# A change to a kernel

A Trainium2 kernel in Tile. Each change is traced through the code before it is run; then its result is given, and at the end why.

## The inputs

From the reference program:

~~~python
D_MODEL = 2048
BATCH = 1
SEQ = 256
DEPTH = 2
N_MIXERS = 3
ROPE_THETA = 500000.0
ROPE_FRACTION = 4
Q_BLOCK = 128
NORM_EPS = 1e-6
ADA_CHUNKS = 6
FFN_HIDDEN = -(-8 * D_MODEL // (3 * 256)) * 256
DA_HEADS = D_MODEL // 128
DA_QK_DIM = 64
DA_V_DIM = 2 * DA_QK_DIM
DA_Q_COLS = DA_HEADS * 2 * DA_QK_DIM
DA_IN = 2 * DA_Q_COLS + DA_HEADS * DA_V_DIM
SSD_INNER = 2 * D_MODEL
SSD_HEAD_DIM = 64
SSD_HEADS = SSD_INNER // SSD_HEAD_DIM
SSD_GROUPS = 8
SSD_HPG = SSD_HEADS // SSD_GROUPS
SSD_STATE = 128
SSD_CONV = 4
SSD_CHUNK = 128
SSD_CONV_DIM = SSD_INNER + 2 * SSD_GROUPS * SSD_STATE
SSD_IN = SSD_INNER + SSD_CONV_DIM + SSD_HEADS
SA_HEADS = D_MODEL // 128
SA_KV_HEADS = 4
SA_HEAD_DIM = 128
SA_REP = SA_HEADS // SA_KV_HEADS
IDX_HEADS = 16
IDX_DIM = 64
TOPK_MAX = 256
SA_IN = SA_HEADS * SA_HEAD_DIM + 2 * SA_KV_HEADS * SA_HEAD_DIM + IDX_HEADS * IDX_DIM + IDX_DIM + IDX_HEADS
kernel_name = 'hybrid_diffattn_ssd_dsa_block'
~~~

The reference program's inputs, by name, type and shape:

~~~text
x: float32 [1, 256, 2048]
c: float32 [1, 2048]
positions: int32 [1, 256]
norm1_g: float32 [2, 2048]
norm2_g: float32 [2, 2048]
ada_w: float32 [2, 2048, 12288]
ada_b: float32 [2, 12288]
ffn_w_gate_up: float32 [2, 2048, 11264]
ffn_w_down: float32 [2, 5632, 2048]
da_w_in: float32 [1, 2048, 6144]
da_w_out: float32 [1, 2048, 2048]
da_q_norm_g: float32 [1, 64]
da_k_norm_g: float32 [1, 64]
da_lambda_q1: float32 [1, 64]
da_lambda_k1: float32 [1, 64]
da_lambda_q2: float32 [1, 64]
da_lambda_k2: float32 [1, 64]
da_subln_g: float32 [1, 128]
ssd_w_in: float32 [1, 2048, 10304]
ssd_conv_w: float32 [1, 4, 6144]
ssd_conv_b: float32 [1, 6144]
ssd_dt_bias: float32 [1, 64]
ssd_a_log: float32 [1, 64]
ssd_d_skip: float32 [1, 64]
ssd_norm_g: float32 [1, 4096]
ssd_w_out: float32 [1, 4096, 2048]
sa_w_in: float32 [0, 2048, 4176]
sa_w_out: float32 [0, 2048, 2048]
sa_q_norm_g: float32 [0, 128]
sa_k_norm_g: float32 [0, 128]
sa_idx_k_norm_g: float32 [0, 64]
~~~

## The kernel

This version passes the check below. Parts that the changes do not touch are left out, as marked.

~~~python
import math
from collections import deque
from contextlib import ExitStack
import concourse.bass as bass
import concourse.tile as tile
from concourse import mybir
from concourse.bass_isa import ReduceOp
from concourse.masks import make_identity
from concourse._compat import with_exitstack
F32 = mybir.dt.float32
F32R = mybir.dt.float32r
BF16 = mybir.dt.bfloat16
I32 = mybir.dt.int32
AF = mybir.ActivationFunctionType
ALU = mybir.AluOpType
AX = mybir.AxisListType
PSUM = bass.MemoryType.PSUM
D = 2048
T = 256
F = 5632
EPS = 1e-6
NEG = -1.0e30
INV_FREQ = [1.0, 0.1939227432012558, 0.03760603070259094, 0.007292664609849453,
            0.0014142135623842478, 0.00027424818836152554, 5.3182957344688475e-05,
            1.0313385246263351e-05]
LAMBDA_INIT = 0.8 - 0.6 * math.exp(-0.3 * 0)
RAW_BUFS = 7
W_BUFS = 4
RIPE = 1
PACE = 2
N_EARLY = 8
EPI = 2
METER = 2000.0
def two_pi_parts():
    r = 2.0 * math.pi
    c1 = math.floor(r * 512.0) / 512.0
    r -= c1
    c2 = math.floor(r * 2.0 ** 21) / 2.0 ** 21
    r -= c2
    c3 = math.floor(r * 2.0 ** 33) / 2.0 ** 33
    return c1, c2, c3, r - c3
@with_exitstack
def block_kernel(ctx: ExitStack, tc: tile.TileContext, x, c, positions, norm1_g, norm2_g, ada_w, ada_b,
# ... lines 44 to 49 left out
        def __init__(self, engine, key, cost):
            self.engine, self.key, self.cost = engine, key, cost
        def __getattr__(self, name):
            fn = getattr(self.engine, name)
            def issue(dst, *a, **k):
                load[self.key] += self.cost(dst, a, k)
                return fn(dst, *a, **k)
            return issue
    def columns(ap):
        n = 1
        for d in ap.shape[1:]:
            n *= d
        return n
    pe = Metered(pe, "pe", lambda d, a, k: columns(d) * (0.42 if a and a[0].dtype == F32R else 0.84) + 3)
    dve = Metered(dve, "dve", lambda d, a, k: columns(d) * 1.04 + 65)
    const = ctx.enter_context(tc.tile_pool(name="const", bufs=1))
    rawp = ctx.enter_context(tc.tile_pool(name="rawp", bufs=RAW_BUFS))
    wp = ctx.enter_context(tc.tile_pool(name="wp", bufs=W_BUFS))
    actp = ctx.enter_context(tc.tile_pool(name="actp", bufs=8))
    rowp = ctx.enter_context(tc.tile_pool(name="rowp", bufs=1))
    t2 = ctx.enter_context(tc.tile_pool(name="t2", bufs=4))
    sm = ctx.enter_context(tc.tile_pool(name="sm", bufs=16))
    psum = ctx.enter_context(tc.tile_pool(name="psum", bufs=4, space=PSUM))
    ctx.enter_context(tc.manual_schedule())
    def bank(tag):
        return psum.tile([128, 512], F32, tag=tag, name=tag, bufs={"mm": 4, "wk": 3, "po": 1}[tag])
    def tmp(name="tmp"):
        return t2.tile([128, 512], F32, tag="t2", name=name)
    def small(n, name="sm"):
        return sm.tile([128, 8], F32, tag="sm", name=name)[:, :n]
    def bcast(ap1, n):
        return bass.AP(tensor=ap1.tensor, offset=ap1.offset, ap=[[0, 128], [1, n]])
    fifo = deque()
    lagging = []
    waiting = {"u": 0, "a": 0}
    limit = {"u": W_BUFS, "a": 4}
    jobs = deque()
    ripe = deque()
    ada = {"rate": 0.0, "acc": 0.0}
    free = {"wk": 3, "po": 1, "epi": EPI, "e0": 3, "e1": 1, "on": 1}
    def take(what, n=1):
        while free[what] < n:
            yield
        free[what] -= n
    def give(what, n=1):
        free[what] += n
    active = []
    pending = deque()
    gap = {"n": 0}
    hurry = []
    def step_all():
        for g in list(active):
            if next(g, StopIteration) is StopIteration:
                active.remove(g)
        gap["n"] -= 1
        if pending and gap["n"] <= 0 and pending[0][0]():
            _, g, n = pending.popleft()
            gap["n"] = n
            if next(g, StopIteration) is not StopIteration:
                active.append(g)
    def room():
        if not ada.get("metered"):
            return True
        if max(load["dve"] + 1200.0 * len(ripe), load["dma"]) > load["pe"] + ada["metered"]:
            return False
        return True
    def tick():
        while ripe and ripe[0][0] <= 0:
            ripe.popleft()[1]()
        for r in ripe:
            r[0] -= 1
        ada["acc"] = min(ada["acc"] + ada["rate"], 4.0)
        for k in ("dve", "dma"):
            load[k] = max(load[k], load["pe"] - 4000.0)
        while ada["acc"] >= 1.0 and jobs and room():
            jobs.popleft()()
            ada["acc"] -= 1.0
        if not jobs:
            ada["acc"] = 0.0
        step_all()
    def flush_jobs():
        while jobs or ripe:
            while ripe:
                ripe.popleft()[1]()
            if jobs:
                jobs.popleft()()
    def flush_steps():
        while active or pending:
            step_all()
    def step_until(gen):
        while gen in active:
            step_all()
    def pop():
        kind, fn = fifo.popleft()
        if kind == "c":
            fn()
            return
        if waiting["u"] <= 1:
            low_parts()
        done = fn()
        waiting[kind] -= 1 if done is None else done
        if kind == "u":
            tick()
    def flush():
        low_parts()
        while fifo:
            pop()
    def call(fn):
        fifo.append(("c", fn))
    def split_unit(w, row, col, n, p=wp):
        raw = rawp.tile([128, 2, 512], F32, tag="raw", name="raw")
        load["dma"] += 1460.0
        sp.dma_start(raw[:, :, :n], w[row:row + 256, col:col + n].rearrange("(a p) n -> p a n", p=128))
        wh = p.tile([128, 2, 512], F32R, tag="wh", name="wh", bufs=W_BUFS)
        wl = p.tile([128, 2, 512], F32R, tag="wl", name="wl", bufs=W_BUFS)
        act.copy(wh[:, :, :n], raw[:, :, :n])
        low_parts()
        lagging.append(lambda: dve.tensor_tensor(wl[:, :, :n], raw[:, :, :n], wh[:, :, :n].bitcast(F32),
                                                 op=ALU.subtract))
        return wh, wl
    def low_parts():
        while lagging:
            lagging.pop(0)()
    def push_unit(w, row, col, n, mm):
        while waiting["u"] >= limit["u"]:
            pop()
        u = split_unit(w, row, col, n)
        waiting["u"] += 1
        fifo.append(("u", lambda: mm(u)))
    def push_raw(w, row, col, fn):
        while waiting["a"] >= limit["a"]:
            pop()
        raw = rawp.tile([128, 2, 512], F32, tag="raw", name="raw")
        load["dma"] += 1460.0
        sp.dma_start(raw, w[row:row + 256, col:col + 512].rearrange("(a p) n -> p a n", p=128))
        waiting["a"] += 1
        fifo.append(("a", lambda: fn(raw)))
    def products(ps, hl, half, w, n, first, last):
        h, l = hl
        wh, wl = w
        for a in range(2):
            k = 2 * half + a
            pe.matmul(ps[:, :n], h[:, k, :], wh[:, a, :n], start=first and a == 0, stop=False)
            pe.matmul(ps[:, :n], h[:, k, :], wl[:, a, :n], start=False, stop=False)
            pe.matmul(ps[:, :n], l[:, k, :], wh[:, a, :n], start=False, stop=last and a == 1)
    class Banks:
        def __init__(self, tags=("mm", "mm")):
            self.tags = tags
            self.b = None
        def __call__(self):
            if self.b is None:
                self.b = [bank(t) for t in self.tags]
            return self.b
    tail = []
    def push_k4(bk, hq, w, row, col, n, first, last, keep=False, between=None):
        def run(u, half):
            def block(b):
                products(bk()[b], hq()[b], half, u, n, first and half == 0, last and half == 1)
            if keep:
                tail.append(block)
                return 0
            for b in range(2):
                block(b)
                if hurry and b == 0:
                    step_all()
            return 1
        for half in range(2):
            push_unit(w, row + half * 256, col, n, lambda u, half=half: run(u, half))
            if between and half == 0:
                between()
        if keep:
            low_parts()
    def split_act(src):
        h = actp.tile([128, 4, 128], F32R, tag="ah", name="ah")
        l = actp.tile([128, 4, 128], F32R, tag="al", name="al")
        act.copy(h, src)
        dve.tensor_tensor(l, src, h.bitcast(F32), op=ALU.subtract)
        return h, l
    ident = const.tile([128, 128], F32, name="ident")
    make_identity(nc, ident)
    class Columns:
        def __init__(self, groups):
            self.groups = groups
            self.st = rawp.tile([128, 8, 128], F32, tag="raw", name="stage")
            for i, (_, aps) in enumerate(groups):
                r = 0
                for a in aps:
                    pool.dma_start(self.st[r:r + a.shape[0], i, :], a)
                    r += a.shape[0]
        def finish(self, i):
            t = self.groups[i][0]
            n = t.shape[1]
            ps = bank("wk")
            pe.transpose(ps[:, :n], self.st[:n, i, :], ident[:n, :n])
            dve.tensor_copy(t, ps[:, :n])
    gcols = const.tile([128, 65], F32, name="gcols")
    bias_cols = [const.tile([128, 64], F32, name=f"bias{l}") for l in range(2)]
    bias_rows = ada_b.rearrange("l (v k p) -> l v k p", v=6, p=128)
    crows = rowp.tile([16, 128], F32, tag="acc", name="crows", bufs=2)
# ... lines 249 to 256 left out
    cT = const.tile([128, 16], F32, name="cT")
    act.activation(cT, ps[:, :16], AF.Silu)
    xt = [const.tile([128, D], F32, name=f"x_{b}") for b in range(2)]
    xq = [[xt[b][:, q * 512:(q + 1) * 512] for q in range(4)] for b in range(2)]
    ones = const.tile([128, 1], F32, name="ones")
    pool.memset(ones, 1.0)
    neghalf = const.tile([128, 16], F32, name="neghalf")
    pool.memset(neghalf, -0.5)
    c32 = const.tile([128, 1], F32, name="c32")
# ... lines 266 to 269 left out
    subc = const.tile([128, 1], F32, name="subc")
    def rstd_of(ss, n, count, name):
        v = small(n, name)
        pool.tensor_scalar(v, ss, 1.0 / count, EPS, op0=ALU.mult, op1=ALU.add)
        pool.tensor_tensor(v, v, neghalf[:, :n], op=ALU.pow)
        return v
    ssq = [[const.tile([128, 4], F32, name=f"ssq_{l}_{b}") for b in range(2)] for l in range(2)]
    def square_sum(src, dst):
        j = tmp("junk")
        act.activation(j, src, AF.Square, accum_out=dst)
    mods = {}
    def ada_job(layer, vec, finish, gate=False):
        st = {}
        last = 16 if gate else 15
        def unit(hf, k):
            def run():
                col = vec * D + hf * 1024
                raw = rawp.tile([128, 2, 512], F32, tag="raw", name="raw")
                rv = raw.rearrange("p a n -> p (a n)")
                load["dma"] += 1460.0
                if k == 16:
                    sp.dma_start(rv, bcast(ada_b[layer, col:col + 1024], 1024))
                else:
                    sp.dma_start(rv, ada_w[layer, k * 128:(k + 1) * 128, col:col + 1024])
                def use():
                    if k == 0:
                        st["acc"] = rowp.tile([128, 1024], F32, tag="acc", name="acc", bufs=2)
                        dve.tensor_scalar(st["acc"], rv, cT[:, 0:1], None, op0=ALU.mult)
                    else:
                        acc = st["acc"]
                        dve.scalar_tensor_tensor(acc, rv, 1.0 / 128.0 if k == 16 else cT[:, k:k + 1], acc,
                                                 op0=ALU.mult, op1=ALU.add)
                    if k == last:
                        acc = st["acc"]
                        ripe.append([1, lambda: finish(acc, hf)])
                ripe.append([RIPE, use])
            return run
        for hf in range(2):
            for k in range(last + 1):
                jobs.append(unit(hf, k))
    def to_cols(acc, finish):
        def steps():
            yield from take("wk")
            ps = bank("wk")
            for k in range(8):
                pe.matmul(ps[:, k:k + 1], acc[:, k * 128:(k + 1) * 128], ones, start=True, stop=True)
            yield
            finish(ps[:, :8])
            give("wk")
        active.append(steps())
    def fin_shift(key, bias):
        t = mods["T", key] = const.tile([128, 16], F32, name=f"sh{key}")
        def f(acc, hf):
            sl = slice(8 * hf, 8 * hf + 8)
            to_cols(acc, lambda ps: dve.tensor_tensor(t[:, sl], ps, bias[:, sl], op=ALU.add))
        return f
    def fin_scale(key, bias, g):
        t = mods["S", key] = const.tile([128, 16], F32, name=f"sc{key}")
        def f(acc, hf):
            sl = slice(8 * hf, 8 * hf + 8)
            def finish(ps):
                dve.tensor_tensor(t[:, sl], ps, bias[:, sl], op=ALU.add)
                dve.scalar_tensor_tensor(t[:, sl], t[:, sl], 1.0, g[:, sl], op0=ALU.add, op1=ALU.mult)
            to_cols(acc, finish)
        return f
    def fin_gate(key):
        def f(acc, hf):
            if hf == 0:
                mods["G", key] = rowp.tile([128, D], F32, tag="gate", name="gate")
            for i in range(2):
                o = hf * 1024 + i * 512
                pool.partition_all_reduce(mods["G", key][:, o:o + 512], acc[:, i * 512:(i + 1) * 512], 128,
                                          ReduceOp.add)
        return f
    class Norm:
        def __init__(self, par, S, Tm):
            self.par, self.S, self.Tm = par, S, Tm
            self.ps, self.r = {}, {}
            self.h = {q: [None, None] for q in range(4)}
        def rstd(self, b):
            s = small(1, "ssum")
            dve.tensor_reduce(s, ssq[self.par][b], axis=AX.X, op=ALU.add)
            self.r[b] = rstd_of(s, 1, D, "rstd")
        def scaled(self, b, q, on_dve=False):
            xn = tmp("xn")
            if on_dve:
                dve.tensor_scalar(xn, xq[b][q], self.r[b], None, op0=ALU.mult)
            else:
                act.mul(xn, xq[b][q], self.r[b])
            return xn
        def transposes(self, b, q, xn, tag="wk"):
            ps = bank(tag)
            for i in range(4):
                pe.transpose(ps[:, i * 128:(i + 1) * 128], xn[:, i * 128:(i + 1) * 128], ident)
            self.ps[b, q] = ps
        def finish(self, b, q, on_act=False, later=False):
            ps = self.ps.pop((b, q))
            hm = tmp("hm")
            h = actp.tile([128, 4, 128], F32R, tag="ah", name="ah")
            l = actp.tile([128, 4, 128], F32R, tag="al", name="al")
            hm3 = hm.rearrange("p (k t) -> p k t", k=4)
            for a in range(2):
                for i in (2 * a, 2 * a + 1):
                    k = 4 * q + i
                    o, p = hm3[:, i, :], ps[:, i * 128:(i + 1) * 128]
                    if on_act:
                        act.activation(o, p, AF.Identity, bias=self.Tm[:, k:k + 1], scale=self.S[:, k:k + 1])
                    else:
                        dve.tensor_scalar(o, p, self.S[:, k:k + 1], self.Tm[:, k:k + 1],
                                          op0=ALU.mult, op1=ALU.add)
            for a in range(2):
                k2 = slice(2 * a, 2 * a + 2)
                act.copy(h[:, k2, :], hm3[:, k2, :])
            self.h[q][b] = (h, l)
            def low():
                for a in range(2):
                    k2 = slice(2 * a, 2 * a + 2)
                    dve.tensor_tensor(l[:, k2, :], hm3[:, k2, :], h[:, k2, :].bitcast(F32), op=ALU.subtract)
            if later:
                return low
            low()
        def push(self, w, col, n, bk, after=None):
            for q in range(4):
                push_k4(bk, lambda q=q: self.h[q], w, q * 512, col, n, q == 0, q == 3)
                if after and q == 1:
                    call(after)
    def ahead_unit(end, i):
        w, col, n = end["next"]
        end.setdefault("xs", []).append(split_unit(w, i * 256, col, n, end["xp"]))
    def cross(end, norm, w, col, n, bk, leave):
        resid, xs = end["resid"], end["xs"]
        def first(b, q, halves=(0, 1)):
            for i in halves:
                products(bk()[b], norm.h[q][b], i, xs[2 * q + i], n, q == 0 and i == 0, False)
        flush()
        for t in tail:
            t(0)
        resid(0)
        norm.rstd(0)
        xn0, xn1 = norm.scaled(0, 0, True), norm.scaled(0, 1)
        for t in tail[:-1]:
            t(1)
        norm.transposes(0, 0, xn0)
        norm.transposes(0, 1, xn1)
        tail[-1](1)
        waiting["u"] -= len(tail)
        tail.clear()
        norm.finish(0, 0)
        low = norm.finish(0, 1, True, True)
        xn2 = norm.scaled(0, 2)
        resid(1)
        low()
        norm.rstd(1)
        xn = {}
        def scale():
            xn[0] = norm.scaled(1, 0, True)
            xn[1] = norm.scaled(1, 1)
        push_k4(bk, lambda: norm.h[2], w, 1024, col, n, False, False, between=scale)
        first(0, 0)
        norm.transposes(0, 2, xn2)
        first(0, 1, (0,))
        norm.transposes(1, 0, xn[0])
        norm.transposes(1, 1, xn[1], "po")
        first(0, 1, (1,))
        norm.finish(1, 0)
        low = norm.finish(1, 1, True, True)
        low2 = norm.finish(0, 2, False, True)
        low()
        low2()
        low_parts()
        xn2 = norm.scaled(1, 2)
        xn3 = norm.scaled(0, 3)
        first(1, 0)
        first(1, 1, (0,))
        norm.transposes(1, 2, xn2)
        first(1, 1, (1,))
        leave()
        norm.finish(1, 2, True)
        norm.transposes(0, 3, xn3)
        push_k4(bk, lambda: norm.h[3], w, 1536, col, n, False, True,
                between=lambda: norm.transposes(1, 3, norm.scaled(1, 3), "po"))
        norm.finish(0, 3)
        low_parts()
        norm.finish(1, 3, True)
    def residual(ps, b, ch, gate, par, final=False):
        t = tmp("res")
        dve.tensor_tensor(t, ps, gate[:, ch * 512:(ch + 1) * 512], op=ALU.mult)
        dve.tensor_tensor(xq[b][ch], xq[b][ch], t, op=ALU.add)
        if final:
            q = sp if ch == 3 else pool
            q.dma_start(out[0, b * 128:(b + 1) * 128, ch * 512:(ch + 1) * 512], xq[b][ch])
        else:
            square_sum(xq[b][ch], ssq[par][b][:, ch:ch + 1])
    def residuals(bk, ch, key, par, final=False, blocks=(0, 1)):
        for b in blocks:
            residual(bk()[b], b, ch, mods["G", key], par, final)
    ph = ExitStack()
    dc = ph.enter_context(tc.tile_pool(name="dc", bufs=1))
    op_ = ph.enter_context(tc.tile_pool(name="op", bufs=8))
    pha = ExitStack()
    dp = pha.enter_context(tc.tile_pool(name="dp", bufs=1))
    cT32 = dp.tile([128, 512], F32, tag="on", name="cT32", bufs=1).rearrange("p (k m) -> p k m", m=32)
    dve.tensor_copy(cT32, cT[:, :, None].to_broadcast([128, 16, 32]))
    posi = dc.tile([128, 2], I32, name="posi")
    pool.dma_start(posi, positions.rearrange("o (b t) -> t (o b)", t=128))
    gbs, gcol = {}, {}
    for nm, g in (("q", q_g), ("k", k_g)):
        gbs[nm] = dc.tile([128, 16], F32, name=f"gb{nm}")
        pool.dma_start(gbs[nm], bcast(g[0], 16))
        gcol[nm] = dc.tile([128, 1], F32, name=f"gc{nm}")
        for cc in range(2):
            pool.dma_start(gcol[nm][64 * cc:64 * cc + 64, :], g[0].rearrange("(d o) -> d o", o=1))
    lv = cols0.st[:, 4:6, :].rearrange("p a (i d) -> p (a i) d", d=64)
    for i, v in enumerate((lq1, lk1, lq2, lk2)):
        pool.dma_start(lv[:, i, :], bcast(v[0], 64))
    ls = dc.tile([128, 2], F32, name="ls")
    def rotary_tables():
        posf = dc.tile([128, 2], F32, name="posf")
        dve.tensor_copy(posf, posi)
        ang = dc.tile([128, 2, 8], F32, name="ang")
        for i in range(8):
            dve.tensor_scalar(ang[:, :, i], posf, INV_FREQ[i], None, op0=ALU.mult)
        lm = tmp("lm")[:, :128].rearrange("p (i d) -> p i d", i=2)
        dve.tensor_tensor(lm, lv[:, 0:4:2, :], lv[:, 1:4:2, :], op=ALU.mult)
        dve.tensor_reduce(ls, lm, axis=AX.X, op=ALU.add)
        yield
        parts = two_pi_parts()
        trig = []
        for name, off in (("sin", 0.0), ("cos", 0.25)):
            t = dc.tile([128, 2, 8], F32, name=name)
            kk = dc.tile([128, 2, 8], F32, name=name + "k")
            kh = dc.tile([128, 2, 8], F32, name=name + "h")
            dve.tensor_scalar(kk, ang, 1.0 / (2.0 * math.pi), off, op0=ALU.mult, op1=ALU.add)
            dve.tensor_scalar(kk, kk, 1.5 * 2.0 ** 23, None, op0=ALU.add)
            dve.tensor_scalar(kk, kk, -1.5 * 2.0 ** 23, None, op0=ALU.add)
            dve.tensor_scalar(kh, kk, 1.5 * 2.0 ** 35, None, op0=ALU.add)
            dve.tensor_scalar(kh, kh, -1.5 * 2.0 ** 35, None, op0=ALU.add)
            dve.tensor_tensor(kk, kk, kh, op=ALU.subtract)
            yield
            src = ang
            for p in parts[:3]:
                dve.scalar_tensor_tensor(t, kh, -p, src, op0=ALU.mult, op1=ALU.add)
                dve.scalar_tensor_tensor(t, kk, -p, t, op0=ALU.mult, op1=ALU.add)
                src = t
            dve.tensor_tensor(kk, kk, kh, op=ALU.add)
            dve.scalar_tensor_tensor(t, kk, -parts[3], t, op0=ALU.mult, op1=ALU.add)
            if off:
                dve.tensor_scalar(t, t, math.pi / 2, None, op0=ALU.add)
# ... lines 518 to 527 left out
        for nm, sc in (("q", 0.125), ("k", 1.0)):
            gb, gc = gbs[nm], gcol[nm]
            A = dc.tile([128, 2, 16], F32, name=f"A{nm}")
            Bt = dc.tile([128, 2, 16], F32, name=f"B{nm}")
# ... lines 532 to 545 left out
    nlam = dc.tile([128, 1], F32, name="nlam")
    negm = dc.tile([128, 128], BF16, name="negm")
# ... lines 548 to 550 left out
    identb = dc.tile([128, 128], BF16, name="identb")
    dve.tensor_copy(identb, ident)
    S0 = const.tile([128, 16], F32, name="S0")
    T0 = const.tile([128, 16], F32, name="T0")
    norm_a = Norm(0, S0, T0)
    hT = norm_a.h
    def push_mods(q, item):
        sl = slice(4 * q, 4 * q + 4)
        for vec in range(2):
            st = {}
            def use(raw, u, st=st, vec=vec):
                if u == 0:
                    st["ps"] = bank(("po", "wk")[vec])
                for a in range(2):
                    k = 2 * u + a
                    g = k % 4
                    pe.matmul(st["ps"][32 * g:32 * g + 32, :], cT32[:, k, :], raw[:, a, :], start=(k < 4),
                              stop=(k >= 12), tile_position=(0, 32 * g), skip_group_check=True)
                if u == 7:
                    st["sb"] = tmp("adasb")
                    act.copy(st["sb"], st["ps"])
            def finish(st=st, vec=vec):
                ps2 = bank("wk")
                for i in range(4):
                    pe.matmul(ps2[:, i:i + 1], st["sb"][:, i * 128:(i + 1) * 128], c32, start=True, stop=True)
                t = S0 if vec else T0
                dve.tensor_tensor(t[:, sl], ps2[:, :4], b_cols[0, vec][:, sl], op=ALU.add)
                if vec:
                    dve.scalar_tensor_tensor(t[:, sl], t[:, sl], 1.0, n1c[0][:, sl], op0=ALU.add, op1=ALU.mult)
# ... lines 580 to 595 left out
    def epilogue(nm, dst, n, src):
# ... lines 597 to 617 left out
        for b in range(2):
            rt = dp.tile([128, 8, 16], F32, tag="rt", name="rt", bufs=2)
# ... lines 620 to 641 left out
    def complete(n, src, in_psum):
        hg, i = keys[n]
        nm = ("q", "k", "v")[i]
        def ahead():
            return hg >= 2 and (begun, ended)[i == 2][hg - 2] < 3
        if in_psum:
            while ahead():
                step_all()
            if i < 2:
                tiles = []
                for b in range(2):
                    t = dp.tile([128, 512], F32, tag="qn", name="qn", bufs=2)
# ... lines 654 to 656 left out
        def steps(src=src):
            while ahead():
                yield
            if i == 2:
                v = dp.tile([128, 2, 512], F32, tag="v", name="v", bufs=2)
                for b in range(2):
                    act.copy(v[:, b, :], src[b])
                ready[n] = v
            else:
                dst = dp.tile([128, 4, 256], F32, tag=f"{nm}T", name=f"{nm}T", bufs=2)
                yield from epilogue(nm, dst, n, src)
# ... lines 668 to 673 left out
    def attend(hg, qb, heads):
        qT, kT = ready[index[hg, 0]], ready[index[hg, 1]]
        begun[hg] += 1
        nk, nh = (qb + 1) * 128, len(heads)
        yield from take("wk", 2)
        sc = [bank("wk"), bank("wk")]
        s3 = [t.rearrange("p (h k) -> p h k", k=nk) for t in sc]
        for i, h in enumerate(heads):
            for cc in range(2):
                r = slice(64 * cc, 64 * cc + 64)
                o = s3[cc][:, i, :]
                pe.matmul(o, qT[r, h, qb * 128:(qb + 1) * 128], kT[r, h, :nk], start=True, stop=False)
                pe.matmul(o[:, nk - 128:], identb, negm, start=False, stop=True)
        yield from take("e0")
        yield from take("e1")
# ... lines 689 to 693 left out
        for cc in range(2):
            m, n = mx[:, 4 * cc:4 * cc + nh], sums[:, 4 * cc:4 * cc + nh]
            dve.tensor_reduce(m, s3[cc], axis=AX.X, op=ALU.max, negate=True)
            ex = dp.tile([128, 512], F32, tag=f"e{cc}", name=f"e{cc}", bufs=(3, 1)[cc])
            ex = ex.rearrange("p (h k) -> p h k", h=nh)
# ... lines 699 to 724 left out
        yield
        while index[hg, 2] not in ready:
            yield
        v = ready[index[hg, 2]]
        if heads[0] == 0:
            yield from take("po")
            pos[hg, qb] = bank("po")
        while (hg, qb) not in pos:
            yield
        po = pos[hg, qb]
        for i, h in enumerate(heads):
            for kb in range(qb + 1):
                pe.matmul(po[:, h * 128:(h + 1) * 128], a[:, i, kb * 128:(kb + 1) * 128],
                          v[:, kb, h * 128:(h + 1) * 128], start=(kb == 0), stop=(kb == qb))
        give("e0")
# ... lines 740 to 746 left out
        for h in range(4):
            hs = slice(h * 128, (h + 1) * 128)
            act.activation(sq[:, hs], po[:, hs], AF.Square, accum_out=ss[:, h:h + 1])
        on = dp.tile([128, 512], F32, tag="on", name="on", bufs=1)
        act.copy(on, po)
        give("po")
        yield
        pool.tensor_tensor(ss, ss, r0, op=ALU.mult)
# ... lines 755 to 770 left out
        oh = op_.tile([128, 4, 128], F32R, tag="oh", name="oh")
        ol = op_.tile([128, 4, 128], F32R, tag="ol", name="ol")
# ... lines 773 to 780 left out
    def push_early(n, q, half):
# ... lines 782 to 784 left out
        bk = part[n, "bk"]
        def run(u):
            for b in range(2):
                products(bk()[b], hT[q][b], half, u, 512, half == 0, half == 1)
        push_unit(wi, q * 512 + half * 256, i * D + hg * 512, 512, run)
        if half == 1:
            def collect():
                if q == 0:
                    tg = ("oh", "ol")[n % 2]
                    part[n] = [op_.tile([128, 4, 128], F32, tag=tg, name=f"part{tg}")
                               .rearrange("p a n -> p (a n)") for b in range(2)]
                for b in range(2):
                    if q == 0:
                        act.copy(part[n][b], bk()[b])
                    else:
                        dve.tensor_tensor(part[n][b], part[n][b], bk()[b], op=ALU.add)
                if q == 3:
                    complete(n, part[n], False)
            call(collect)
    ada_job(0, 3, fin_shift("f0", b_cols[0, 3]))
    ada_job(0, 4, fin_scale("f0", b_cols[0, 4], n2c[0]))
    ada_job(0, 2, fin_gate("m0"), gate=True)
    xns = {}
    e0s = [dp.tile([128, 512], F32, tag="e0", name="e0", bufs=3) for b in range(2)]
    e1s = [dp.tile([128, 512], F32, tag=t, name=t, bufs=n) for t, n in (("e0", 3), ("e1", 1))]
    vs = dp.tile([128, 2, 512], F32, tag="v", name="v", bufs=2)
# ... lines 811 to 815 left out
        elif i == 7:
            def small_columns():
                for k in range(3):
                    cols0.finish(k)
                dve.tensor_scalar(subc, gcols[:, 64:65], 1.0 - LAMBDA_INIT, None, op0=ALU.mult)
            call(small_columns)
        elif i in (6, 9):
            b = i // 9
            def squares():
                for q in range(4):
                    square_sum(xq[b][q], ssq[0][b][:, q:q + 1])
                norm_a.rstd(b)
            call(squares)
        elif i == 11:
            def normed():
                for q in range(4):
                    for b in range(2):
                        t = xns[b, q] = (tmp("xn") if q == 0 else (e0s, e1s, vs)[q - 1][b])
                        act.mul(t, xq[b][q], norm_a.r[b])
            call(normed)
    LAG = 7
    todo = deque()
    span = [0, 0]
    scale_finish = {}
    def item(i, q):
        if q == 0:
            first_item(i)
            return
        if i == (1 if q == 1 else 2):
            call(scale_finish[q - 1])
        if i == (2 if q == 1 else 4):
            call(lambda: [norm_a.finish(b, q - 1) for b in range(2)])
        p = 16 * (q - 1) + i
        if p == 3:
            flush()
        if p == 4 or i == LAG and q > 1:
            todo.extend((n, q - 1, half) for n in range(n_early) for half in range(2))
            span[:] = p, 16 * q + LAG - 1
        while todo and len(todo) * (span[1] - span[0]) > 2 * n_early * (span[1] - p):
            push_early(*todo.popleft())
    for q in range(4):
        if q == 1:
            call(lambda: active.append(rotary_tables()))
            call(lambda: ada.update(rate=2.0, metered=METER))
        scale_finish[q] = push_mods(q, lambda i, q=q: item(i, q))
    for k in range(len(todo)):
        if k == 2:
            call(scale_finish[3])
        elif k == 4:
            call(lambda: [norm_a.finish(b, 3) for b in range(2)])
        push_early(*todo.popleft())
    call(lambda: ada.update(rate=2.0))
    for n in range(n_early):
        for half in range(2):
            push_early(n, 3, half)
    for n in range(n_early, 12):
        hg, i = keys[n]
        bk = Banks()
        norm_a.push(wi, i * D + hg * 512, 512, bk)
        call(lambda n=n, bk=bk: complete(n, bk(), True))
    wo = da_out[0]
    call(lambda: hurry.append(1))
    bks = [Banks(t) for t in (("mm", "mm"), ("mm", "mm"), ("wk", "wk"), ("wk", "po"))]
    for ch in (0, 1):
        for g in range(3):
            push_k4(bks[ch], lambda g=g: oT[g], wo, g * 512, ch * 512, 512, g == 0, False)
    call(flush_steps)
    call(lambda: (hurry.clear(), ada.update(rate=1.0, metered=0)))
    for ch in (0, 1):
        push_k4(bks[ch], lambda: oT[3], wo, 3 * 512, ch * 512, 512, False, True)
    end = {"next": (ffn_gu[0], 0, 512)}
    for ch in (2, 3):
        for g in range(4):
            if (ch, g) == (3, 0):
                pha.close()
                phx = ExitStack()
                end["xp"] = phx.enter_context(tc.tile_pool(name="xp0", bufs=1))
            if ch == 3:
                ahead_unit(end, g)
            push_k4(bks[ch], lambda g=g: oT[g], wo, g * 512, ch * 512, 512, g == 0, g == 3, ch == 3 and g >= 2)
            if (ch, g) == (2, 3):
                call(flush_jobs)
            if (ch, g) in ((2, 3), (3, 0), (3, 1)):
                call(lambda i={3: 0, 0: 1, 1: 2}[g]: residuals(bks[i], i, "m0", 1))
    def leave_da():
        phx.close()
        ph.close()
    def dump(end):
        flush()
        for b in range(2):
            for t in tail:
                t(b)
            end["resid"](b)
        end["leave"]()
        for b in range(2):
            sp.dma_start(out[0, b * 128:(b + 1) * 128, :], xt[b])
    end.update(resid=lambda b: residuals(bks[3], 3, "m0", 1, blocks=(b,)), leave=leave_da)
    if upto == "da":
        dump(end)
        return
    def ffn(layer, end, first_jobs, final):
        key = f"f{layer}"
        st = {}
        top, low = ExitStack(), ExitStack()
        wgu, wdn = ffn_gu[layer], ffn_dn[layer]
        norm = Norm(1, mods["S", key], mods["T", key])
        def enter():
            end["leave"]()
            if layer == 0:
                ssd_consts()
            st["low"] = low.enter_context(tc.tile_pool(name=f"low{layer}", bufs=1))
            st["top"] = top.enter_context(tc.tile_pool(name=f"top{layer}", bufs=1))
            first_jobs()
            ada.update(rate=len(jobs) / 164, metered=0)
        aT = []
        def gate_done(bk, sg):
            for b in range(2):
                s = tmp("sg")
                act.activation(s, bk()[b], AF.Silu)
                sg.append(s)
        def up_done(j, bk, sg):
            for b in range(2):
                dve.tensor_tensor(sg[b], sg[b], bk()[b], op=ALU.mult)
            def rest():
                yield
                at = []
                for b in range(2):
                    ps = bank("wk")
                    for i in range(4):
                        pe.transpose(ps[:, i * 128:(i + 1) * 128], sg[b][:, i * 128:(i + 1) * 128], ident)
                    t = st["top" if j < 6 else "low"].tile([128, 4, 128], F32, name=f"aT_{j}_{b}")
                    act.copy(t, ps.rearrange("p (k t) -> p k t", k=4))
                    at.append(t)
                aT.append(at)
            active.append(rest())
        hl = {}
        def split(j):
            hl[j] = [split_act(aT[j][b]) for b in range(2)]
        for j in range(11):
            sg = []
            bk = Banks()
            if j == 0:
                cross(end, norm, wgu, 0, 512, bk, enter)
            else:
                norm.push(wgu, j * 512, 512, bk)
            call(lambda bk=bk, sg=sg: gate_done(bk, sg))
            bk = Banks()
            norm.push(wgu, F + j * 512, 512, bk, (lambda: split(0)) if j == 10 else None)
            call(lambda j=j, bk=bk, sg=sg: up_done(j, bk, sg))
            if layer == 0 and j in (2, 4):
                call(ssd_load if j == 2 else ssd_finish)
        nxt = {"next": (ssd_in[0], 9856, 448)}
        def down():
            flush_jobs()
            ada_job(layer, 5, fin_gate(key), gate=True)
            ada["rate"] = 34 / 72
        def free_top():
            top.close()
            if not final:
                phx = ExitStack()
                nxt["xp"] = phx.enter_context(tc.tile_pool(name=f"xp{layer + 1}", bufs=1))
                nxt["leave"] = lambda: (phx.close(), low.close())
        call(down)
        bks = [Banks(t) for t in (("mm", "mm"), ("mm", "mm"), ("wk", "wk"), ("wk", "po"))]
        order = [(j, ch) for j in range(9) for ch in range(4)]
        order += [(j, ch) for j in (9, 10) for ch in range(3)] + [(9, 3), (10, 3)]
        for j, ch in order:
            if (j, ch) == (0, 2):
                call(flush_steps)
            if not final and (j, ch) in ((9, 0), (9, 1), (9, 2), (10, 0)):
                ahead_unit(nxt, ch if j == 9 else 3)
            push_k4(bks[ch], lambda j=j: hl[j], wdn, j * 512, ch * 512, 512, j == 0, j == 10, j >= 9 and ch == 3)
            if ch == 0 and j < 10:
                call(lambda j=j: split(j + 1))
            if (j, ch) == (6, 0):
                call(free_top)
            if j == 10 and ch < 3:
                if ch == 0:
                    call(flush_jobs)
                call(lambda ch=ch: residuals(bks[ch], ch, key, 0, final))
        nxt["resid"] = lambda b: residuals(bks[3], 3, key, 0, final, blocks=(b,))
        if final:
            flush()
# ... lines 999 to 1004 left out
    H = {}
    def ssd_consts():
        const2 = ctx.enter_context(tc.tile_pool(name="const2", bufs=1))
        for nm, n in (("cw0", 96), ("cw1", 96), ("cb", 80), ("dsk", 64), ("aneg", 64), ("dtb", 64)):
            H[nm] = const2.tile([128, n], F32, name=nm)
    def ssd_load():
        cwv = conv_w[0].rearrange("w (k p) -> (w k) p", p=128)
        H["cols"] = Columns([(H["cw0"], [cwv[0:96]]), (H["cw1"], [cwv[96:192]]),
                             (H["cb"], [conv_b[0].rearrange("(k p) -> k p", p=128),
                                        ssd_ng[0].rearrange("(k p) -> k p", p=128)])])
        for nm, v in (("dsk", d_skip), ("aneg", a_log), ("dtb", dt_bias)):
            act.dma_start(H[nm], bcast(v[0], 64))
    def ssd_finish():
        for i in range(3):
            H["cols"].finish(i)
        act.activation(H["aneg"], H["aneg"], AF.Exp)
        dve.tensor_scalar(H["aneg"], H["aneg"], -1.0, None, op0=ALU.mult)
    def jobs0():
        ada_job(1, 0, fin_shift("m1", b_cols[1, 0]))
        ada_job(1, 1, fin_scale("m1", b_cols[1, 1], n1c[1]))
        ada_job(1, 3, fin_shift("f1", b_cols[1, 3]))
    end = ffn(0, end, jobs0, False)
    if upto == "ffn0":
        dump(end)
        return
    ph, phd, phb, phq = [ExitStack() for _ in range(4)]
    S = {}
    norm = Norm(0, mods["S", "m1"], mods["T", "m1"])
    acd = tc.dram_tile([64, 256], F32, name="acd")
    ada_f1 = fin_scale("f1", b_cols[1, 4], n2c[1])
    def enter():
        end["leave"]()
        S["y0"] = ph.enter_context(tc.tile_pool(name="y0", bufs=1))
        sd = phd.enter_context(tc.tile_pool(name="sd", bufs=1, side="right"))
        S["cb"] = sd.tile([128, 8, 384], F32, name="cb")
        for nm in ("dt", "acum"):
            S[nm] = sd.tile([128, 2, 64], F32, name=nm)
        for nm in ("toend", "eac1"):
            S[nm] = sd.tile([128, 64], F32, name=nm)
        S["gp"] = phd.enter_context(tc.tile_pool(name="gp", bufs=1, side="right"))
        bp = S["bp"] = phb.enter_context(tc.tile_pool(name="bp", bufs=1, side="right"))
        S["all1"] = bp.tile([128, 128], F32, name="all1")
        pool.memset(S["all1"], 1.0)
        tri = S["tri"] = bp.tile([128, 128], F32, name="tri")
# ... lines 1049 to 1051 left out
        S["bc"] = bp.tile([128, 16, 256], F32, name="bc")
        ada_job(1, 4, ada_f1)
        ada_job(1, 2, fin_gate("m1"), gate=True)
        ada["rate"] = len(jobs) / 180
    def tap(j, ct):
        t = H[f"cw{j // 2}"]
        i = (j % 2) * 48 + ct
        return t[:, i:i + 1]
    def conv_tiles(banks, n, dst, cts):
# ... lines 1061 to 1063 left out
        def transposes(p):
            ps = bank("wk")
            for i in range(min(2, n - p)):
                for b in range(2):
                    pe.transpose(ps[:, i * 256 + b * 128:i * 256 + (b + 1) * 128],
                                 dst[:, p + i, b * 128:(b + 1) * 128], ident)
            return ps
# ... lines 1071 to 1073 left out
        for k in range(n):
            src, d, ct = ps[:, (k % 2) * 256:(k % 2) * 256 + 256], dst[:, k, :], cts + k
            act.activation(d, src, AF.Identity, bias=H["cb"][:, ct:ct + 1], scale=tap(3, ct))
            for j in range(3):
                m = 3 - j
                dve.scalar_tensor_tensor(d[:, m:], src[:, :256 - m], tap(j, ct), d[:, m:],
                                         op0=ALU.mult, op1=ALU.add)
            if k % 2 or k == n - 1:
                give("wk")
            if k % 2 and k < n - 1:
# ... lines 1084 to 1088 left out
    def start(gen):
        if next(gen, StopIteration) is not StopIteration:
            active.append(gen)
        return gen
    def step_sizes(ps):
        bp, dt, acum = S["bp"], S["dt"], S["acum"]
        xr, e, z, z2, s = [bp.tile([128, 2, 64], F32, name=f"dt_{i}") for i in range(5)]
# ... lines 1096 to 1120 left out
        for b in range(2):
            pe.matmul(ps[:, b * 64:(b + 1) * 64], S["tri"], z[:, b, :], start=True, stop=True)
        pe.matmul(ps[:, 128:192], S["all1"], z[:, 0, :], start=True, stop=True)
        yield
        dve.tensor_copy(acum, ps[:, 0:128].rearrange("p (b h) -> p b h", b=2))
# ... lines 1126 to 1135 left out
        at = bp.tile([64, 256], F32, name="at")
# ... lines 1137 to 1140 left out
    def state_products():
        bc, cb, tri = S["bc"], S["cb"], S["tri"]
        for g in range(8):
            yield from take("wk")
            ps = bank("wk")
            pe.matmul(ps[:, 0:256], bc[:, g, 0:128], bc[:, 8 + g, :], start=True, stop=True)
            pe.matmul(ps[:, 256:384], bc[:, g, 128:256], bc[:, 8 + g, 128:256], start=True, stop=True)
            if g % 2:
                yield
# ... lines 1150 to 1155 left out
        S["y1"] = ph.enter_context(tc.tile_pool(name="y1", bufs=1))
        S["gq"] = phq.enter_context(tc.tile_pool(name="gq", bufs=1, side="right"))
        load_decay(0)
        yield
    def hb(ap):
        return ap[:, :, None].to_broadcast([128, 8, 64])
    def h3(ap):
        return ap.rearrange("p (h d) -> p h d", d=64)
    def x_steps(g, banks):
        gp, h0 = S["gp"], 8 * g
        xc = gp.tile([128, 4, 256], F32, tag="xc", name="xc")
        yield from conv_tiles(banks, 4, xc, 4 * g)
        for b in range(2):
# ... lines 1169 to 1173 left out
            if b == 0:
                while g and ("done", g - 1) not in S:
                    yield
                xdt = S["xdt", g] = gp.tile([128, 2, 512], F32, tag="xdt", name="xdt")
                xsd = S["xsd", g] = gp.tile([128, 2, 512], F32, tag="xsd", name="xsd")
# ... lines 1179 to 1181 left out
    def load_decay(g):
        abc = S["abc", g] = S["gq"].tile([128, 8, 256], F32, tag="abc", name="abc")
        sp.dma_start(abc, bass.AP(tensor=acd.tensor, offset=acd.offset + 8 * g * 256,
                                  ap=[[0, 128], [256, 8], [1, 256]]))
    def y_steps(g, banks):
        h0 = 8 * g
        while ("abc", g) not in S:
            yield
        sz = S["gq"].tile([128, 2, 512], F32, tag="sz", name="sz")
# ... lines 1191 to 1201 left out
        def masked(b):
            cbd = cb[:, g, 0:128] if b == 0 else cb[:, g, 256:384]
            dve.tensor_tensor(dec[b], dec[b], cbd[:, None, :].to_broadcast([128, 8, 128]), op=ALU.mult)
        def intra(b):
            py = bank("wk")
            for h in range(8):
                pe.matmul(py[:, h * 64:(h + 1) * 64], dec[b][:, h, :], xdt[:, b, h * 64:(h + 1) * 64],
                          start=True, stop=True)
            return py
        act.activation(dec[0], dec[0], AF.Exp, scale=-1.0)
# ... lines 1212 to 1216 left out
        yield
        while xg[g] in active:
            yield
        xdt, xsd = S["xdt", g], S["xsd", g]
# ... lines 1221 to 1230 left out
        yield
        yield from take("po")
        pi = bank("po")
        pe.matmul(pi, cb[:, g, 128:256], xe, start=True, stop=True)
        dve.tensor_tensor(y[0], y[0], sz[:, 0, :], op=ALU.mult)
        dve.tensor_tensor(y[1], py1, y[1], op=ALU.add)
# ... lines 1237 to 1242 left out
        dve.tensor_tensor(y[1], y[1], yi, op=ALU.add)
        give("po")
        yield
        if g < 7:
# ... lines 1247 to 1254 left out
        yT = S["yT", g] = S["y0" if g < 4 else "y1"].tile([128, 2, 4, 128], F32, name=f"yT{g}")
        for b in range(2):
# ... lines 1257 to 1260 left out
            if b:
                S["done", g] = True
            yield
            dve.tensor_tensor(yT[:, b], ps.rearrange("p (k t) -> p k t", k=4),
# ... lines 1265 to 1270 left out
    wi = ssd_in[0]
    for col, n in ((9856, 448), (8192, 512), (8704, 384), (9088, 384), (9472, 384)):
        bk = Banks()
        if n == 448:
            cross(end, norm, wi, col, n, bk, enter)
        else:
            norm.push(wi, col, n, bk)
        def take_bc(bk=bk, n=n, col=col):
            nt = 3 if n == 448 else n // 128
            t0 = (col - 8192) // 128
            gens = [conv_tiles(bk(), nt, S["bc"][:, t0:t0 + nt, :], 32 + t0)]
            if n == 448:
                gens.append(step_sizes(bk()))
            if col == 9472:
                last = gens[0]
                def then():
                    yield from last
                    yield from state_products()
# ... lines 1289 to 1293 left out
    def split(cp, g):
        if g == 7 and cp == 0:
            flush_steps()
        hl[cp, g] = [split_act(S["yT", g][:, b]) for b in range(2)]
    for g in range(8):
        bk = Banks()
        norm.push(wi, 4096 + g * 512, 512, bk)
        def take_x(g=g, bk=bk):
            if g:
                step_until(xg[g - 1])
            xg[g] = start(x_steps(g, bk()))
        call(take_x)
        bk = Banks()
        norm.push(wi, g * 512, 512, bk, (lambda: split(0, 0)) if g == 7 else None)
        def take_z(g=g, bk=bk):
            yg[g] = start(y_steps(g, bk()))
# ... lines 1310 to 1312 left out
    def free_work():
        phq.close()
        phd.close()
        phx = ExitStack()
        nxt["xp"] = phx.enter_context(tc.tile_pool(name="xp_s", bufs=1))
        nxt["leave"] = lambda: (phx.close(), ph.close())
    order = [(g, ch) for g in range(8) for ch in (0, 1)] + [(g, ch) for g in range(6) for ch in (2, 3)]
    order += [(6, 2), (7, 2), (6, 3), (7, 3)]
    bks = [Banks(t) for t in (("mm", "mm"), ("mm", "mm"), ("wk", "wk"), ("wk", "po"))]
    seen = []
    for g, ch in order:
# ... lines 1324 to 1329 left out
    for g, ch in order:
# ... lines 1331 to 1336 left out
        if g >= 4 and g < 6 and ch >= 2:
            ahead_unit(nxt, 2 * (g - 4) + ch - 2)
        push_k4(bks[ch], lambda cp=cp, g=g: hl[cp, g], wo, g * 512, ch * 512, 512, g == 0, g == 7, g >= 6 and ch == 3)
        if g == 7 and ch < 3:
            if ch == 0:
                call(flush_jobs)
            call(lambda ch=ch: residuals(bks[ch], ch, "m1", 1))
    nxt["resid"] = lambda b: residuals(bks[3], 3, "m1", 1, blocks=(b,))
    end = nxt
    if upto == "ssd":
        dump(end)
        return
    ffn(1, end, lambda: None, True)
_INS = ['x', 'c', 'positions', 'norm1_g', 'norm2_g', 'ada_w', 'ada_b', 'ffn_w_gate_up', 'ffn_w_down',
        'da_w_in', 'da_w_out', 'da_q_norm_g', 'da_k_norm_g', 'da_lambda_q1', 'da_lambda_k1',
        'da_lambda_q2', 'da_lambda_k2', 'da_subln_g', 'ssd_w_in', 'ssd_conv_w', 'ssd_conv_b',
        'ssd_dt_bias', 'ssd_a_log', 'ssd_d_skip', 'ssd_norm_g', 'ssd_w_out']
def kernel(**inputs):
    import numpy as _np
    import concourse.bacc as _bacc
    from concourse.bass_utils import run_bass_kernel_spmd as _run
    nc = _bacc.Bacc("TRN2", target_bir_lowering=False, num_devices=1)
    arrays, args = {}, []
    for name in _INS:
        a = _np.ascontiguousarray(inputs[name])
        arrays[f"in_{name}"] = a
        args.append(nc.dram_tensor(f"in_{name}", a.shape, mybir.dt.from_np(a.dtype), kind="ExternalInput").ap())
    o = nc.dram_tensor("out_0", (1, T, D), F32, kind="ExternalOutput").ap()
# ... lines 1365 to 1369 left out
~~~

## The check

Each version is built for the chip and then run in the instruction-level simulator with its race detector on. The run must end, and the outputs must be finite and agree with the reference within bounds. A version can fail by a data race, a semaphore race, a deadlock, NaN or inf, wrong values, a read of memory that it has not written, or a refusal by the build. The simulator fills memory that was never written with NaN and refuses most reads of bytes that still belong to an earlier tile. Tile gives a tile its slot at its first write; tiles of one tag take their slots in the order in which the code first writes them, while other ready work may be reordered; a deadlock over slots is found when the kernel is built.

## Change 1, to the kernel above

~~~diff
--- before.py
+++ after.py
@@ -127,12 +127,13 @@
         if not jobs:
             ada["acc"] = 0.0
         step_all()
-    def flush_jobs():
-        while jobs or ripe:
+    def flush_jobs(left=0):
+        while len(jobs) > left:
+            jobs.popleft()()
             while ripe:
                 ripe.popleft()[1]()
-            if jobs:
-                jobs.popleft()()
+        while ripe:
+            ripe.popleft()[1]()
     def flush_steps():
         while active or pending:
             step_all()
@@ -426,8 +427,8 @@
             xn[1] = norm.scaled(1, 1)
         push_k4(bk, lambda: norm.h[2], w, 1024, col, n, False, False, between=scale)
         first(0, 0)
+        first(0, 1, (0,))
         norm.transposes(0, 2, xn2)
-        first(0, 1, (0,))
         norm.transposes(1, 0, xn[0])
         norm.transposes(1, 1, xn[1], "po")
         first(0, 1, (1,))
@@ -438,16 +439,16 @@
         low2()
         low_parts()
         xn2 = norm.scaled(1, 2)
-        xn3 = norm.scaled(0, 3)
+        xn3 = [norm.scaled(b, 3) for b in range(2)]
         first(1, 0)
         first(1, 1, (0,))
         norm.transposes(1, 2, xn2)
         first(1, 1, (1,))
         leave()
         norm.finish(1, 2, True)
-        norm.transposes(0, 3, xn3)
-        push_k4(bk, lambda: norm.h[3], w, 1536, col, n, False, True,
-                between=lambda: norm.transposes(1, 3, norm.scaled(1, 3), "po"))
+        norm.transposes(0, 3, xn3[0])
+        norm.transposes(1, 3, xn3[1], "po")
+        push_k4(bk, lambda: norm.h[3], w, 1536, col, n, False, True)
         norm.finish(0, 3)
         low_parts()
         norm.finish(1, 3, True)
@@ -880,7 +881,7 @@
         for g in range(3):
             push_k4(bks[ch], lambda g=g: oT[g], wo, g * 512, ch * 512, 512, g == 0, False)
     call(flush_steps)
-    call(lambda: (hurry.clear(), ada.update(rate=1.0, metered=0)))
+    call(lambda: hurry.clear())
     for ch in (0, 1):
         push_k4(bks[ch], lambda: oT[3], wo, 3 * 512, ch * 512, 512, False, True)
     end = {"next": (ffn_gu[0], 0, 512)}
@@ -893,10 +894,10 @@
             if ch == 3:
                 ahead_unit(end, g)
             push_k4(bks[ch], lambda g=g: oT[g], wo, g * 512, ch * 512, 512, g == 0, g == 3, ch == 3 and g >= 2)
-            if (ch, g) == (2, 3):
-                call(flush_jobs)
-            if (ch, g) in ((2, 3), (3, 0), (3, 1)):
-                call(lambda i={3: 0, 0: 1, 1: 2}[g]: residuals(bks[i], i, "m0", 1))
+            if (ch, g) in ((2, 1), (2, 3)):
+                call(lambda left=17 * (3 - ch): flush_jobs(left))
+            if (ch, g) in ((2, 2), (2, 3), (3, 1)):
+                call(lambda i={2: 0, 3: 1, 1: 2}[g]: residuals(bks[i], i, "m0", 1))
     def leave_da():
         phx.close()
         ph.close()
~~~

### Trace

**1. The hunks in order.**
- `flush_jobs(left=0)`: stops with `left` jobs in the deque and drains `ripe` after each job and at the end.
- `cross`, first place: `first(0, 1, (0,))` is issued before `norm.transposes(0, 2, xn2)`. PE order only; banks "mm" and "wk".
- `cross`, second place: both `norm.scaled(b, 3)` are made early, in tag "t2" (4 slots). `transposes(1, 3, ..., "po")` leaves the `between` hook.
- After `flush_steps`: `rate=1.0, metered=0` is removed, so `rate=2.0` and `metered=2000.0` stay.
- Loop over ch 2, 3: flushes at (2,1) and (2,3) with `left=17 * (3 - ch)`. Residuals 0, 1, 2 at (2,2), (2,3), (3,1). Touches tag "gate", banks of `bks[0..2]`, `ssq[1]`.

**2. `flush_jobs` itself.** Does the new loop drop a ripe entry? A job appends `[RIPE, use]`. The inner `while ripe` runs it, and the last `use` appends the `finish` entry, which the same loop pops. If no job is run, the trailing `while ripe` drains. With `left=0` all jobs and uses end, as for the callers in `ffn`. In the old order `ripe` was emptied before the first job; here one raw tile is taken before that. `ripe` holds few entries and `raw` has 7 slots. A raw tile's slot is claimed by its DMA, and uses of older tiles may sit after that write in code order. At rate 2 with RIPE 1, about 4 tiles wait in `ripe`, and `tick` already issues new jobs above such a population. Up to 4 unit raws were read by `act.copy` and by `low_parts`, which `pop` or the next split forces. Nothing printed shows 7 unreleased raws here.

**3. `cross`, PE order.** `first(0, 1, (0,))` reads `norm.h[0][1]` and `xs[0]`. `h[0][1]` comes from `norm.finish(0, 1, True, True)`, and its low part from `low()`, both above. `products` starts bank `bk()[1]` with `start=True` at q == 0, i == 0, and `first(0, 1, (1,))` continues it. `transposes(0, 2, xn2)` takes a "wk" slot whose former users were finished. Closed by `low = norm.finish(0, 1, True, True)` preceding the call.

**4. `cross`, slots of "t2".** Written in order: xn2 (block 1, q 2), xn3[0], xn3[1], then `hm` of `finish(1, 2, True)`. That makes four tiles in four slots. The earlier `hm` of (1,0), (1,1), (0,2) have their last readers in `finish`, `low()` and `low2()`, all issued before. The next `hm`, for (0,3), takes the slot of xn2, whose reader `norm.transposes(1, 2, xn2)` stands earlier. No cycle.

**5. `cross`, "po" bank.** There is one buffer. `transposes(1, 1, xn[1], "po")` is read by `finish(1, 1, ...)` before `transposes(1, 3, xn3[1], "po")`. `leave()` lies between and closes pools unrelated to t2 or psum. "wk" holds (1,2), finished, then (0,3). The final `push_k4` places two units; `waiting["u"]` goes from 2 to 4, and the test `>= limit` is made at 2 and 3, so nothing pops before `finish(0, 3)` and `finish(1, 3)`. Its lambda reads `norm.h[3]` only at pop. Closed.

**6. Residual order.** Residual 0 at (2,2) reads `bks[0]`, whose last product is oT[3] with `last=True`, pushed before ch 2. `bks[2]` ends with g == 3, before residual 2 at (3,1). The banks are complete. What remains is the gate.

**7. Who writes the gate.** `ada_job(0, 2, fin_gate("m0"), gate=True)` appends 17 jobs per half, 34 in all, behind 32 + 32 others: 98. `fin_gate` writes, for hf 0, columns 0..1023, and for hf 1, 1024..2047, by `pool.partition_all_reduce`. `residual` reads `gate[:, ch*512:(ch+1)*512]`. So ch 0 and 1 need hf 0, and ch 2 and 3 need hf 1, meaning all 98 jobs plus the final `finish`.

**8. The value of `left`.** At (2,1), ch = 2, so left = 17 * 1 = 17. Hf 0 is therefore complete, and residuals 0 and 1 are covered. At (2,3), ch is again 2, so left = 17 again. The value 0 would need ch = 3, and no pair with ch = 3 is in the list. So no call empties `jobs` before residual 2. The removed line did `flush_jobs` to zero at (2,3).

**9. Can the ticks finish the 17?** Between the flush at (2,3) and residual 2 lie the units of (3,0) and (3,1): 4 pops, 4 ticks. Each tick adds 2.0 to `acc`, capped at 4.0. From a full cap at most 4 + 2 + 2 + 2 = 10 jobs run, and typically 8 or fewer under `room()`. Seventeen cannot be run in four ticks. If 17 are present after (2,3), at least 7 remain, the accumulator of hf 1 is unfinished, and columns 1024..1535 of the gate are unwritten.

**10. Could fewer than 17 be left by then?** That depends on the meter, since `metered=0` is gone. Per unit PE gains 12 * 218 = 2616, DMA 1460, so a unit's DMA slack is 1156, less than one job's 1460. Through (3,1) there are 64 + 32 + 12 + 4 + 8 + 4 = 124 units: 143k. Against this stand 64 raw loads of `push_mods` at 1460 each with 866 of PE work, about -38k, the look-ahead of up to 4 units, about -6k, and the `ahead_unit` loads, about -4k. Attention and epilogues add perhaps 40k of PE work. That gives at most about 95 jobs on the DMA meter, not 98. The vector meter binds further: each unit costs 1130 there, each job 1130 plus 1200 per ripe entry, and attention and epilogues use the same engine. Unused slack beyond 4000 is discarded by `load[k] = max(load[k], load["pe"] - 4000.0)`. Parts of `attend`, `epilogue`, `complete`, `first_item` and `push_early` are left out, so the count is an estimate. It still points to jobs left at residual 2, and the finish must also ripen after the last one.

**11. What residual 2 then does.** `dve.tensor_tensor(t, ps, gate[:, 1024:1536], op=ALU.mult)` is issued before the `partition_all_reduce` for those columns. The tile exists through hf 0, so there is no missing key. Tag "gate" has one buffer and this is its first tile, so no older data lies there. Tile orders the later write after this read, so there is no race, but the bytes read were never written and hold the NaN fill.

**12. Weighing.** The `cross` hunks and the new loop body close. The fault is the second flush keeping 17 jobs because `ch` is 2 at both places. Residual 2 is then expected to read half 1 of the gate before any write. The alternative name is NaN, as a consequence of the same read; the unwritten read comes first. The remaining doubt is whether the meter drains all 98 jobs in time. The forecast is a failure by a read of unwritten memory.

Verdict before the run: it reads memory that it has not written, or goes out of bounds (chance of passing: 10 in 100).

### Result

The version read memory that it had not written, or went out of bounds.

~~~text
RuntimeError: Attempt to read data for sbuf tensor gate_4228 (id: 773) accessed memory that's uninitialized
~~~

## Trying a fix

Steps 8 and 11 found it: `gate_4228` is the "gate" tile whose half 1 residual 2 reads unwritten, because `left` is 17 at (2,3) as well. A repair must keep 17 at (2,1) and supply 0 at (2,3), so `left` must follow `g`.

~~~diff
--- before.py
+++ after.py
@@ -896,5 +896,5 @@
             push_k4(bks[ch], lambda g=g: oT[g], wo, g * 512, ch * 512, 512, g == 0, g == 3, ch == 3 and g >= 2)
             if (ch, g) in ((2, 1), (2, 3)):
-                call(lambda left=17 * (3 - ch): flush_jobs(left))
+                call(lambda left=17 if g == 1 else 0: flush_jobs(left))
             if (ch, g) in ((2, 2), (2, 3), (3, 1)):
                 call(lambda i={2: 0, 3: 1, 1: 2}[g]: residuals(bks[i], i, "m0", 1))
~~~

At (2,3) the deque and `ripe` now empty, so both halves of the gate are issued before residual 2; half 0 is still complete before residual 0. The new load is at most 17 gate jobs in one burst, with no `to_cols` bank among them. The earlier burst at (2,1) already got through the build, so slots are a small worry. The later `cross` values could hide a second fault. Chance of passing: 88 in 100.

The patched version passed the check.

The run confirms that emptying the queue at (2,3) removes the unwritten read, and the check found no second fault; it was not run on a chip. The patch cures the fault and keeps the rest of the change. "`left` must follow `g`" is too strong: a flush to 0 at (3,0) would also precede residual 2. One call of `finish` issues both column pieces of half 1, so the first unwritten read of that half is residual 2's.

## Why change 1 failed

Tile orders a read and a write of the same bytes of one tile as the code issues them, so a read issued before the write sees the old bytes; the check refuses residual 2's read here, because those bytes were never written. Before the change, an unconditional `flush_jobs` at (2,3) stood ahead of all three residuals. A chip would multiply by whatever SBUF held and add it to `xq`, so it would be harmed too.

The trace in hindsight. Step 8 decided it. Step 7's 98 jobs and step 10's 124 units and 143k recount correctly. Step 3 is false in its details: `first(0, 1, (0,))` has b = 0 and q = 1, so it reads `norm.h[1][0]` and `xs[2]` and continues bank `bk()[0]` with `start=False`; `first(0, 0)` had started that bank. Its conclusion stands, since `norm.finish(0, 1, True, True)` and its `low()` both come earlier.

Step 9's "If 17 are present after (2,3)" is left unproved: from the flush at (2,1) there are eight ticks, and the rate alone would allow 4 + 7 * 2 = 18 jobs. The 17th would run only in the last of them, though, and its `use` and `finish` ripen in later ticks, so 17 jobs left at (2,1) could not be finished before residual 2.

Whether fewer were left by then rests on the meter in step 10. There "perhaps 40k" is a guess over left-out lines, and 95 against 98 is a thin margin. "The vector meter binds further" is not shown either: a unit leaves 2616 - 1130 = 1486 there, more than one job's 1130, and the vector work of attention and epilogues lies in left-out lines. The failing run settles that doubt: some of the gate was still unwritten at a read. It does not show how many jobs remained. In the patched version the meter no longer matters to residual 2, because the flush at (2,3) runs whatever is left.

To carry over. When one full drain of a work queue is split into partial drains whose remainder is computed from the loop index, evaluate the remainder at each listed index, and check that every job whose result a reader needs is sure to have run, its finish included, before that reader is issued.
